# A change to a kernel

A Trainium2 kernel in raw Bass. Each change is traced through the code before it is run; then its result is given, and at the end why.

## The inputs

From the reference program:

~~~python
D_MODEL = 1024
BATCH = 1
SEQ = 1024
DEPTH = 1
DEC_BATCH = 8
DEC_SEQ = 16
PAST_LEN = 512
CHUNK = 64
RET_HEADS = 4
RET_DK = D_MODEL // RET_HEADS
RET_DV = D_MODEL // RET_HEADS
HG_DK = 128
HG_HEADS = D_MODEL // HG_DK
HG_DV = D_MODEL // HG_HEADS
HG_BLOCK = 16
D_FF = 4 * D_MODEL
ROPE_BASE = 10000.0
EPS = 1e-6
RET_QK = RET_HEADS * RET_DK
RET_V = RET_HEADS * RET_DV
HG_QK = HG_HEADS * HG_DK
HG_V = HG_HEADS * HG_DV
IN_SIZES = (RET_QK, RET_QK, RET_V, RET_V, HG_QK, HG_QK, HG_V, HG_V, D_MODEL, D_MODEL)
D_IN = RET_QK * 2 + RET_V * 2 + HG_QK * 2 + HG_V * 2 + D_MODEL * 2
kernel_name = 'retnet_hgrn2_gated_parallel_stream'
_drawn_inputs = setup_inputs
def setup_inputs(seed: int = 0) -> dict:
    key = jax.random.key(seed)
    ks = jax.random.split(key, 16)
    f32 = jnp.float32
    nrm = lambda k, shape, s: jax.random.normal(k, shape, f32) * s
    return {
        'x_prompt': nrm(ks[0], (BATCH, SEQ, D_MODEL), 1.0),
        'x_sample': nrm(ks[1], (DEC_BATCH, DEC_SEQ, D_MODEL), 1.0),
        'state_ret': nrm(ks[2], (DEPTH, DEC_BATCH, RET_HEADS, RET_DK, RET_DV), 0.5),
        'state_hgrn': nrm(ks[3], (DEPTH, DEC_BATCH, HG_HEADS, HG_DK, HG_DV), 0.5),
        'lb_logits': nrm(ks[4], (DEPTH + 1, HG_QK), 0.5),
        'w_in': nrm(ks[5], (DEPTH, D_MODEL, D_IN), D_MODEL ** -0.5),
        'w_a': nrm(ks[6], (DEPTH, RET_V, D_MODEL), RET_V ** -0.5),
        'w_b': nrm(ks[7], (DEPTH, HG_V, D_MODEL), HG_V ** -0.5),
        'w_out': nrm(ks[8], (DEPTH, D_MODEL, D_MODEL), D_MODEL ** -0.5),
        'w_up': nrm(ks[9], (DEPTH, D_MODEL, D_FF), D_MODEL ** -0.5),
        'w_down': nrm(ks[10], (DEPTH, D_FF, D_MODEL), D_FF ** -0.5),
        'g_pre_mix': 1.0 + nrm(ks[11], (DEPTH, D_MODEL), 0.05),
        'g_post_mix': 1.0 + nrm(ks[12], (DEPTH, D_MODEL), 0.05),
        'g_pre_ffn': 1.0 + nrm(ks[13], (DEPTH, D_MODEL), 0.05),
        'g_post_ffn': 1.0 + nrm(ks[14], (DEPTH, D_MODEL), 0.05),
    }
def setup_inputs(seed=0):
    import zlib
    import numpy as np
    out = dict(_drawn_inputs(seed))
    spreads = {}
    factors = {}
    for name, (base, spread) in spreads.items():
        noise = np.random.default_rng([zlib.crc32(name.encode()), seed]).standard_normal(out[name].shape)
        drawn = base * np.exp(spread * noise) if base else spread * noise
        out[name] = __import__('jax').numpy.asarray(drawn.astype(out[name].dtype))
    for name, factor in factors.items():
        out[name] = (out[name] * factor).astype(out[name].dtype)
    return out
~~~

## The kernel

This version passes the check below. Parts that the changes do not touch are left out, as marked.

~~~python
import concourse.bass as bass
from concourse import mybir
from contextlib import ExitStack
F32 = mybir.dt.float32
F32R = mybir.dt.float32r
U32 = mybir.dt.uint32
ALU = mybir.AluOpType
ACT = mybir.ActivationFunctionType
P = 128
D = 1024
KT = D // P
TP = 1024
NS, TS = 8, 16
T = TP + NS * TS
NT = T // P
NTP = TP // P
CH = T // 3
NC = 3
TPC = NT // NC
RH, RD = 4, 256
HH, HD = 8, 128
FF = 4 * D
DIN = 10 * D
LEV = 7
LEVS = 4
PAST = 512
EPS = 1e-6
RET_SLOTS = 8 * NC
HG_BLOCKS = 5
HG_SLOTS = HG_BLOCKS * NC
RA = 8
HA = 3
R_NORM = (12, 15, 18)
H_NORM = (8, 11, 13)
class Chain:
    def __init__(self, eng, sem):
        self.eng, self.sem, self.n = eng, sem, 0
    def __call__(self, ins):
        self.n += 1
        ins.then_inc(self.sem, 1)
        self.eng.wait_ge(self.sem, self.n)
    def reset(self):
        self.eng.sem_clear(self.sem)
        self.n = 0
def program(nc, a, o, scr):
    ctx = ExitStack()
    with ctx:
        def sem(name):
            return ctx.enter_context(nc.semaphore(name))
        def sb(name, shape, dt=F32, stack=ctx):
            return stack.enter_context(nc.sbuf_tensor(name, shape, dt))
# ... lines 52 to 54 left out
        OF = [sb(f"OF{i}", [P, D], F32, pf) for i in range(2)]
        pf.close()
        XH, XL = sb("XH", [P, KT, T], F32R), sb("XL", [P, KT, T], F32R)
        WRAW = [sb(f"WRAW{i}", [P, 1024]) for i in range(2)]
        WHI = [sb(f"WHI{i}", [P, KT, P], F32R) for i in range(2)]
        WLO = [sb(f"WLO{i}", [P, KT, P], F32R) for i in range(2)]
# ... lines 61 to 63 left out
        LB = sb("LB", [P, 2, HH])
        LBM = sb("LBM", [P, HH])
        LBC = sb("LBC", [P, 2, HH])
# ... lines 67 to 71 left out
        psum = [ctx.enter_context(nc.psum_tensor(f"bank{i}", [P, 512], F32)) for i in range(8)]
        PT, PSC, PRB, PO, PST = psum[3], psum[4], psum[5], psum[6], psum[7]
        p0 = ExitStack()
        XR = [sb(f"XR{i}", [P, D], F32, p0) for i in range(NT)]
        HR = [sb(f"HR{i}", [P, D], F32, p0) for i in range(2)]
        TM = [sb(f"TM{i}", [P, 4, P], F32, p0) for i in range(2)]
        SQJ = sb("SQJ", [P, D], F32, p0)
        p0.close()
        pa = ExitStack()
        ZST = [sb(f"ZST{i}", [P, T], F32, pa) for i in range(2)]
        KVT = [sb(f"KVT{i}", [P, 2, 256], F32, pa) for i in range(2)]
        ATT = [sb(f"ATT{i}", [P, P], F32, pa) for i in range(2)]
        SQ = sb("SQ", [P, 2, CH], F32, pa)
        SG = sb("SG", [P, 2, CH], F32, pa)
        MS = sb("MS", [P, TPC], F32, pa)
        RST = sb("RST", [P, TPC], F32, pa)
        DG = sb("DG", [P, TPC, P], F32, pa)
        UB = sb("UB", [P, 2, CH], F32, pa)
        ones = sb("ones", [P, P], F32, pa)
        MK = sb("MK", [P, LEV, 64], U32, pa)
        RM = sb("RM", [P, NS], F32, pa)
        pr = ExitStack()
        ZQ = sb("ZQ", [P, 2, T], F32, pr)
        ZK = sb("ZK", [P, 2, T], F32, pr)
        ZV = sb("ZV", [P, 2, T], F32, pr)
        ZG = [sb(f"ZG{i}", [P, 2, CH], F32, pr) for i in range(2)]
        QR = sb("QR", [P, 2, T], F32, pr)
        KR = sb("KR", [P, 2, T], F32, pr)
        QX = ZQ
        RTMP = sb("RTMP", [P, 2, CH], F32, pr)
        PTMP = sb("PTMP", [P, 2, CH], F32, pr)
        CS = sb("CS", [P, 2, T], F32, pr)
        HC = sb("HC", [P, 4 * P + 12], F32, pr)
        XI = HC[:, 0:2 * P].rearrange("p (a n) -> p a n", a=2)
        DM = HC[:, 2 * P:4 * P].rearrange("p (a n) -> p a n", a=2)
        ZETA, G128, G16 = (HC[:, 4 * P + i:4 * P + i + 1] for i in range(3))
        SR = sb("SR", [P, 2, RD], F32, pr)
        S8B = sb("S8B", [P, 4, 2, RD], F32, pr)
        S8A = ZK[:, :, :].rearrange("p a t -> p (a t)")[:, 0:4 * 2 * RD].rearrange("p (b d e) -> p b d e", b=4, d=2)
# ... lines 111 to 113 left out
        HZ = [sb(f"HZ{i}", [P, T], F32, ph) for i in range(4)]
        FG = HZ[1]
        KK, PP, RR = (sb(n, [P, T], F32, ph) for n in ("KK", "PP", "RR"))
        QP, KRH = (sb(n, [P, T], F32, ph) for n in ("QP", "KRH"))
        OH = QP
        QE = [sb(f"QE{i}", [P, LEV, CH // 2], F32, ph) for i in range(2)]
        KE = [sb(f"KE{i}", [P, LEV, CH], F32, ph) for i in range(2)]
        FT = sb("FT", [P, CH], F32, ph)
        SH = sb("SH", [P, HD], F32, ph)
        SH8 = sb("SH8", [P, NS, HD], F32, ph)
        KM8 = [(SQ, SG, UB)[b // 3][:, 1, (b % 3) * HD:(b % 3 + 1) * HD] for b in range(NS)]
        URAW = sb("URAW", [P, CH], F32, ph)
        UA = [[HZ[k // NC][:, k % NC * CH:(k % NC + 1) * CH] for k in range(KT - 1)] + [URAW[:, :]]] + \
# ... lines 127 to 130 left out
        MIX = sb("MIX", [P, KT, T], F32, pb)
# ... lines 132 to 135 left out
        MG = [sb(f"MG{i}", [P, T], F32, pb) for i in range(2)]
# ... lines 137 to 139 left out
        WOH, WOL = sb("WOH", [P, KT, D], F32R, pd), sb("WOL", [P, KT, D], F32R, pd)
# ... lines 141 to 147 left out
        GB = sb("GB", [P, D], F32, pd2)
        pd2.close()
        pe_ = ExitStack()
        UH, UL = sb("UH", [P, 4, T], F32R, pe_), sb("UL", [P, 4, T], F32R, pe_)
        ACC = sb("ACC", [P, NT, D], F32, pe_)
        WDH, WDL = sb("WDH", [P, 4, D], F32R, pe_), sb("WDL", [P, 4, D], F32R, pe_)
# ... lines 154 to 158 left out
        mm = sem("mm")
# ... lines 160 to 185 left out
        R, H = Heads("r"), Heads("h")
# ... lines 187 to 202 left out
        NRB = 10 * KT
        NB1 = NRB + 2 * KT
        W_OUT = NB1
        W_FFN = W_OUT + KT
        def half(n):
            return n // 2, n % 2
        def z_block(n):
            if n < 32:
                h, j = divmod(n, 8)
                return (j // 2) * D + h * RD + (j % 2) * P, n
            if n < 40:
                h, j = divmod(n - 32, 4)
                return (4 + j) * D + h * HD, n
            i, j = divmod(n - 40, HG_BLOCKS)
            if i < 6 and j < 4:
                return (4 + j) * D + (i + 2) * HD, 40 + 4 * i + j
            mi = i if i < 6 else 6 + (n - 70)
            return 8 * D + mi * P, 64 + mi
        def w_item(n):
            return n if n < NRB + KT else 2 * n - NRB - KT
        def w_row(k):
            return w_item(NRB + KT + k) + 1
        def w_src(w):
            if w < NRB:
                c = z_block(w)[0]
                return a["w_in"][0, :, c:c + P].rearrange("(k p) n -> p k n", p=P)
            if w < NRB + KT:
                c = (w - NRB) * P
                return a["w_a"][0, :, c:c + P].rearrange("(k p) n -> p k n", p=P)
            for k in range(KT):
                if w == w_row(k):
                    return a["w_out"][0, k * P:(k + 1) * P, :].rearrange("p (k n) -> p k n", n=P)
                if w == w_item(NRB + KT + k):
                    return a["w_b"][0, :, k * P:(k + 1) * P].rearrange("(k p) n -> p k n", p=P)
        def as_block(t):
            return t[:, :].rearrange("p (k n) -> p k n", k=KT)
        def row_bank(t, q):
            return psum[((7, 3) if t == 0 else (0, 1) if t % 2 else (2, 7))[q]]
        def plain(x):
            return x.bitcast(F32)
        def y_store(sp, t):
            sp.wait_ge(y_ok, t + 1)
            dst = o["y_p"][0, t * P:(t + 1) * P, :] if t < NTP else o["y_s"].rearrange("b t d -> (b t) d")
            sp.dma_start(dst, OF[t % 2][:, :]).then_inc(y_st[t % 2], 16)
        def ret_done(e):
            e.wait_ge(R.u_st, 16 * 3 * RH + 16)
            e.wait_ge(R.sr_st, 16 * RH + 16)
            for s in R.s8_st:
                e.wait_ge(s, 32 * RH + 16)
        def hg_done(e):
            e.wait_ge(H.u_st, 16 * 3 * HH + 16)
            e.wait_ge(H.sr_st, 16 * HH + 16)
            e.wait_ge(H.s8_st[0], 16 * HH + 16)
            for q in range(2):
                e.wait_ge(z_st[q], 16 * NRB // 2)
        block = ctx.enter_context(nc.Block())
        @block.sync
        def _(sp):
            def load_w(w):
                m, p = half(w)
                if w >= 2:
                    sp.wait_ge(w_lo, w - 1)
                sp.dma_start(as_block(WRAW[p]), w_src(w)).then_inc(w_raw[p], 16)
            def store_z(n):
                m, p = half(n)
                sp.wait_ge(ev, NC * n + NC)
                sp.dma_start(zs[z_block(n)[1]], ZST[p][:, :]).then_inc(z_st[p], 16)
            def z_stored(n):
                for q in (n, n - 1):
                    if q >= 0:
                        sp.wait_ge(z_st[q % 2], 16 * (q // 2 + 1))
            def rows(tt, dst, s):
                src = a["x_prompt"][0, tt * P:(tt + 1) * P, :] if tt < NTP else \
                    a["x_sample"].rearrange("b t d -> (b t) d")
                sp.dma_start(dst[:, :], src).then_inc(s, 16)
            def store_u(h, c):
                sp.wait_ge(H.u_ok, 3 * h + c + 2)
                sp.dma_start(us[KT + h, :, c * CH:(c + 1) * CH], UB[:, 0, :]).then_inc(H.u_st, 16)
# ... lines 281 to 300 left out
            for h in range(RH):
                for j in range(8):
# ... lines 303 to 305 left out
                    if j == 0:
                        z_stored(n - 1)
                        if h:
                            sp.wait_ge(R.o_ev, 9 * h + 1)
                            sp.wait_ge(R.u_ok, 3 * h + 1)
                            sp.wait_ge(R.st_ev, 16 * h + 1)
                        z = zs[8 * h:8 * h + 8].rearrange("(g e) p t -> g p e t", e=2)
                        sp.dma_start(HC[:, :], a["c_ret"][h]).then_inc(R.in_[3], 16)
# ... lines 314 to 320 left out
                        for d in range(2):
                            sp.dma_start(S8B[:, :, d, :], a["state_ret"][0, 4:8, h, d * P:(d + 1) * P, :]
                                         .rearrange("b p e -> p b e")).then_inc(R.s8_in[1], 16)
                        for c in range(2):
                            sp.dma_start(ZG[c][:, :, :], z[3][:, :, c * CH:(c + 1) * CH]).then_inc(R.g_in[c], 16)
                    if j == 2:
                        sp.wait_ge(R.k_ok, h + 1)
                        sp.wait_ge(R.q_ok, h + 1)
                        for d in range(2):
                            sp.dma_start(S8A[:, :, d, :], a["state_ret"][0, 0:4, h, d * P:(d + 1) * P, :]
                                         .rearrange("b p e -> p b e")).then_inc(R.s8_in[0], 16)
                    for c in range(NC):
                        if j == (4, 5, 7)[c]:
# ... lines 334 to 337 left out
                            sp.dma_start(us[2 * h:2 * h + 2, :, c * CH:(c + 1) * CH].rearrange("e p t -> p e t"),
                                         UB[:, :, :]).then_inc(R.u_st, 16)
                sp.wait_ge(R.st_ev, 16 * h + 9)
                sp.dma_start(o["ret_p"][0, 0, h].rearrange("(d p) e -> p d e", p=P), SR[:, :, :]).then_inc(R.sr_st, 16)
                sp.wait_ge(R.st_ev, 16 * h + 17)
                for g, t8 in enumerate((S8A, S8B[:, :, :, :])):
                    for d in range(2):
                        sp.dma_start(o["ret_s"][0, 4 * g:4 * g + 4, h, d * P:(d + 1) * P, :]
                                     .rearrange("b p e -> p b e"), t8[:, :, d, :]).then_inc(R.s8_st[g], 16)
            def load_q(h):
                for i in (1, 0, 2):
                    sp.dma_start(HZ[i][:, :], zs[32 + 4 * h + i]).then_inc(H.in_[i], 16)
            def load_ua():
                for i in range(2):
                    sp.dma_start(HZ[i][:, :].rearrange("p (k t) -> p k t", k=NC),
                                 us[NC * i:NC * i + NC, :, 0:CH].rearrange("k p t -> p k t")).then_inc(ua_in[0], 16)
                for k in (KT - 2, KT - 1):
                    sp.dma_start(UA[0][k], us[k, :, 0:CH]).then_inc(ua_in[0], 16)
                for c in (1, 2):
                    cs = slice(c * CH, (c + 1) * CH)
                    sp.dma_start(KE[c - 1][:, :, :], us[0:LEV, :, cs].rearrange("k p t -> p k t")).then_inc(ua_in[c], 16)
                    sp.dma_start(UA[c][LEV], us[LEV, :, cs]).then_inc(ua_in[c], 16)
# ... lines 360 to 362 left out
            for h in range(HH):
                for j in range(HG_BLOCKS):
# ... lines 365 to 367 left out
                    if j == 0:
# ... lines 369 to 373 left out
                        sp.dma_start(SH8[:, :, :], a["state_hgrn"][0, :, h].rearrange("b p e -> p b e"))\
                            .then_inc(H.s8_in[0], 16)
                    if j == HG_BLOCKS - 1:
                        sp.wait_ge(H.att, 9 * h + 10)
                        if h < HH - 1:
                            load_q(h + 1)
# ... lines 380 to 384 left out
                store_u(h, 2)
                sp.wait_ge(H.st_ev, 16 * h + 9)
                sp.dma_start(o["hg_p"][0, 0, h], SH[:, :]).then_inc(H.sr_st, 16)
                sp.wait_ge(H.st_ev, 16 * h + 17)
                sp.dma_start(o["hg_s"][0, :, h].rearrange("b p e -> p b e"), SH8[:, :, :]).then_inc(H.s8_st[0], 16)
            store_z(NRB - 1)
# ... lines 391 to 435 left out
            mlp_w(FF // 512 - 1, True)
            sp.wait_ge(mm, NC * NB1 + 12 * (FF // 512))
            for i in range(2):
                sp.wait_ge(x1_st[i], 16 * ((NT + 1 - i) // 2))
# ... lines 440 to 452 left out
        def _(pe):
            def norm_transpose(tt, src):
                b = 3 + 2 * (tt % 2)
                pe.wait_ge(n_hr, tt + 1)
                for g in range(2):
                    if tt >= 2:
                        pe.wait_ge(n_tm, 2 * (tt - 2) + g + 1)
                    for i in range(4):
                        k = 4 * g + i
                        last = pe.transpose(psum[b + g][:, i * P:(i + 1) * P], src[:, k * P:(k + 1) * P], ident[:, :])
                    last.then_inc(n_tp, 1)
            def gemm(n, m, p, c, first=False, w=None, part=range(KT)):
                if c == 0:
                    pe.wait_ge(w_lo, (n if w is None else w) + 1)
                if not first:
                    pe.wait_ge(ev, NC * (n - 1) + c + 1)
                s = slice(c * CH, (c + 1) * CH)
                for k in part:
                    pe.matmul(psum[c][:, 0:CH], WHI[p][:, k, :], XH[:, k, s], start=(k == 0), stop=False)
                    pe.matmul(psum[c][:, 0:CH], WHI[p][:, k, :], XL[:, k, s], start=False, stop=False)
                    last = pe.matmul(psum[c][:, 0:CH], WLO[p][:, k, :], XH[:, k, s], start=False, stop=(k == KT - 1))
                if part[-1] == KT - 1:
                    last.then_inc(mm, 1)
            for s in (R.rb, H.rb, R.st_full, H.st_full):
                pe.sem_inc(s, 1)
            pe.wait_ge(c_in, 48)
            for tt in range(NT):
                norm_transpose(tt, HR[tt % 2])
                if tt in (3, 6):
                    pe.wait_ge(n_xh, 2 * tt)
                    pe.wait_ge(n_xl, 2 * tt)
                    gemm(0, 0, 0, tt // 3 - 1, first=True, part=range(0, KT // 2))
# ... lines 485 to 495 left out
            def ret_a(h, t):
                s = slice(t * P, (t + 1) * P)
                if t == 0:
                    pe.wait_ge(R.in_[2], 16 * h + 16)
                    pe.wait_ge(R.q_ok, h + 1)
                    pe.wait_ge(R.k_ok, h + 1)
                    pe.wait_ge(R.kz8, 8 * h + 1)
                pe.wait_ge(R.kv, 9 * h + t + 1)
                for e in range(2):
                    pe.transpose(PT[:, e * P:(e + 1) * P], ZV[:, e, s], ident[:, :])
                for e in range(2):
                    last = pe.transpose(PT[:, (2 + e) * P:(3 + e) * P], KR[:, e, s], ident[:, :])
                last.then_inc(R.t_full, 1)
                pe.wait_ge(R.att, 9 * h + t + 1)
                pe.matmul(PSC[:, 0:P], KR[:, 0, s], QR[:, 0, s], start=True, stop=False)
                pe.matmul(PSC[:, 0:P], KR[:, 1, s], QR[:, 1, s], start=False, stop=True).then_inc(R.sc, 1)
            def ret_b(h, t):
                s = slice(t * P, (t + 1) * P)
                kv, at = KVT[t % 2], ATT[t % 2]
                pe.wait_ge(R.kv, 9 * h + t + 2)
                pe.wait_ge(R.att, 9 * h + t + 2)
                pe.wait_ge(R.o_ev, 9 * h + t + 1)
                pe.wait_ge(R.st_ev, 16 * h + t + 1)
                if t == NT - 1:
                    pe.wait_ge(R.s8_in[0], 32 * h + 32)
                    pe.wait_ge(R.s8_in[1], 32 * h + 32)
                for e in range(2):
                    es = slice(e * P, (e + 1) * P)
                    last = pe.matmul(PO[:, es], kv[:, 0, es], at[:, :], start=(e == 0), stop=(t == 0), skip_group_check=True)
                    if 0 < t < NT - 1:
                        for d in range(2):
                            last = pe.matmul(PO[:, es], SR[:, d, es], QX[:, d, s], start=False, stop=(d == 1), skip_group_check=True)
                    if t == NT - 1:
                        for b in range(NS):
                            st = S8A[:, b, :, :] if b < 4 else S8B[:, b - 4, :, :]
                            for d in range(2):
                                last = pe.matmul(PO[:, e * P + b * TS:e * P + (b + 1) * TS], st[:, d, es],
                                                 QX[:, d, TP + b * TS:TP + (b + 1) * TS],
                                                 start=False, stop=(b == NS - 1 and d == 1), skip_group_check=True)
                last.then_inc(R.o_full, 1)
                if t < NT - 1:
                    for d in range(2):
                        last = pe.matmul(PST[:, d * RD:(d + 1) * RD], kv[:, 1, d * P:(d + 1) * P], kv[:, 0, :],
                                         start=(d == 0), stop=(d == 1), skip_group_check=True)
                    last.then_inc(R.st_full, 1)
                    return
                for b in range(NS):
                    bank = (PST, PRB)[b % 2]
                    pe.wait_ge(R.kz8, 8 * h + b + 2)
                    if b == 1:
                        pe.wait_ge(R.w_ok, 3 * h + 3)
                    if b >= 2:
                        pe.wait_ge(R.st_ev, 16 * h + 8 + b)
                    for d in range(2):
                        last = pe.matmul(bank[:, d * RD:(d + 1) * RD], KZ8[b % 2][:, d * P:(d + 1) * P], kv[:, 0, :],
                                         start=(d == 0), stop=(d == 1), skip_group_check=True)
                    last.then_inc(R.st_full, 1)
            def head_sum(K, h, c, ne):
                pe.wait_ge(K.sq, 3 * h + c + 1)
                pe.wait_ge(K.w_ok, 3 * h + c + 1)
                if c == 2:
                    pe.wait_ge(K.st_ev, 16 * h + 17)
                for r in range(TPC):
                    for e in range(ne):
                        last = pe.matmul(PRB[:, r:r + 1], SQ[:, e, r * P:(r + 1) * P], ones[:, 0:1],
                                         start=(e == 0), stop=(e == ne - 1))
                last.then_inc(K.rb, 1)
            def head_spread(K, h, c):
                pe.wait_ge(K.dg, 3 * h + c + 1)
                pe.matmul(PRB[:, 0:CH], ones[:, :], DG[:, :, :].rearrange("p r t -> p (r t)"),
                          start=True, stop=True).then_inc(K.rbb, 1)
            with pe.Fori(0, RH) as h:
                for s in range(RET_SLOTS):
                    j, c = divmod(s, NC)
                    gemm(8 + 8 * h + j, 4 + 4 * h + j // 2, j % 2, c)
                    for i in range(NC):
                        if s == R_NORM[i]:
                            head_sum(R, h, i, 2)
                        if s == R_NORM[i] + 1:
                            head_spread(R, h, i)
                    for t in range(NT):
                        if s == RA + t:
                            ret_a(h, t)
                        if s == RA + 1 + t:
                            ret_b(h, t)
            def hg_a(h, t):
                s = slice(t * P, (t + 1) * P)
                c, r = divmod(t, TPC)
                if t == 0:
                    pe.wait_ge(H.in_[2], 16 * h + 16)
                    pe.wait_ge(H.fk, h + 1)
                    pe.wait_ge(H.kz8, 8 * h + 1)
                if r == 0:
                    pe.wait_ge(H.q_ok, 3 * h + c + 1)
                    pe.wait_ge(H.k_ok, 3 * h + c + 1)
                pe.wait_ge(H.kv, 9 * h + t + 1)
                pe.wait_ge(H.att, 9 * h + t + 1)
                pe.transpose(PT[:, 0:P], HZ[2][:, s], ident[:, :])
                tr = pe.transpose(PT[:, P:2 * P], KRH[:, s], ident[:, :])
                if t == NT - 1:
                    tr.then_inc(H.t_full, 1)
                last = pe.matmul(PSC[:, 0:P], KK[:, s], HZ[0][:, s], start=True, stop=True, skip_group_check=True)
                kt = slice(r * P, (r + 1) * P)
                qt = slice(r * 64, (r + 1) * 64)
                for l in range(min(6, LEV if t < NT - 1 else LEVS)):
                    last = pe.matmul(PSC[:, P + 64 * l:P + 64 * (l + 1)], KE[c % 2][:, l, kt], QE[c % 2][:, l, qt],
                                     start=True, stop=True, skip_group_check=True)
                last.then_inc(H.sc, 1)
                if t < NT - 1:
                    last = pe.matmul(PT[:, 2 * P:2 * P + 64], KE[c % 2][:, 6, kt], QE[c % 2][:, 6, qt], start=True, stop=True)
                    last.then_inc(H.t_full, 1)
            def hg_b(h, t):
                s = slice(t * P, (t + 1) * P)
                kv, at = KVT[t % 2], ATT[t % 2]
                pe.wait_ge(H.kv, 9 * h + t + 2)
                pe.wait_ge(H.att, 9 * h + t + 2)
                pe.wait_ge(H.o_ev, 9 * h + t + 1)
                pe.wait_ge(H.st_ev, 16 * h + t + 1)
                if t == NT - 1:
                    pe.wait_ge(H.s8_in[0], 16 * h + 16)
                last = pe.matmul(PO[:, 0:P], kv[:, 0, 0:P], at[:, :], start=True, stop=(t == 0), skip_group_check=True)
                if 0 < t < NT - 1:
                    last = pe.matmul(PO[:, 0:P], SH[:, :], QP[:, s], start=False, stop=True, skip_group_check=True)
                if t == NT - 1:
                    for b in range(NS):
                        last = pe.matmul(PO[:, b * TS:(b + 1) * TS], SH8[:, b, :], QP[:, TP + b * TS:TP + (b + 1) * TS],
                                         start=False, stop=(b == NS - 1), skip_group_check=True)
                last.then_inc(H.o_full, 1)
                if t < NT - 1:
                    pe.matmul(PST[:, 0:P], kv[:, 1, 0:P], kv[:, 0, 0:P], start=True, stop=True).then_inc(H.st_full, 1)
                    return
                pe.wait_ge(H.kz8, 8 * h + 9)
                for b in range(NS):
# ... lines 629 to 632 left out
                    if b % 4 == 3:
                        last.then_inc(H.st_full, 1)
            pe.wait_ge(R.kv, 9 * RH + 1)
            pe.wait_ge(R.kz8, 8 * RH + 1)
            pe.wait_ge(R.att, 9 * RH + 1)
            pe.wait_ge(R.o_ev, 9 * RH + 1)
            pe.wait_ge(R.st_ev, 16 * RH + 1)
            pe.wait_ge(R.w_ok, 3 * RH + 1)
            def hg_pair(i):
# ... lines 642 to 675 left out
            def up(g, b, c):
                s = slice(c * CH, (c + 1) * CH)
                for k in range(KT):
                    pe.matmul(psum[c][:, 0:CH], WHI[b % 2][:, k, :], XH[:, k, s], start=(k == 0), stop=False)
                    pe.matmul(psum[c][:, 0:CH], WHI[b % 2][:, k, :], XL[:, k, s], start=False, stop=False)
                    last = pe.matmul(psum[c][:, 0:CH], WLO[b % 2][:, k, :], XH[:, k, s], start=False, stop=(k == KT - 1))
                last.then_inc(mm, 1)
            pe.wait_ge(w_lo, W_OUT + KT)
            pe.wait_ge(H.kv, 9 * HH + 1)
            pe.wait_ge(H.kz8, 8 * HH + 1)
            pe.wait_ge(H.att, 9 * HH + 1)
            pe.wait_ge(H.o_ev, 9 * HH + 1)
            pe.wait_ge(H.st_ev, 16 * HH + 1)
            pe.wait_ge(H.w_ok, 3 * HH + 1)
            for t in range(NT + 2):
# ... lines 691 to 719 left out
            pe.wait_ge(d_x1, NT)
            def mlp(g, first):
                for b in range(4):
                    pe.wait_ge(w_lo, W_FFN + 8 * g + 2 * b + 1)
# ... lines 724 to 749 left out
        def _(act):
            ch = Chain(act, act_ch)
            def copy(dst, src):
                return act.activation(dst, src, ACT.Copy)
            def whi(w, p, m, src, dst, free=None):
                act.wait_ge(w_raw[p], 16 * m + 16)
                if free is not None:
                    act.wait_ge(mm, free)
                copy(dst, src).then_inc(w_hi, 1)
            def whi_block(n, m, p, free=True):
                whi(n, p, m, as_block(WRAW[p]), WHI[p][:, :, :], 3 * n - 3 if free else None)
            def evac(n, m, p, c, first=False):
                act.wait_ge(mm, NC * n + c + 1)
                if c == 0 and not first:
                    act.wait_ge(z_st[p], 16 * m)
                copy(ZST[p][:, c * CH:(c + 1) * CH], psum[c][:, 0:CH]).then_inc(ev, 1)
            def norm_sq(tt, src, junk):
                if tt:
                    act.wait_ge(n_ss, tt)
                act.activation(junk[:, :], src[:, :], ACT.Square, accum_out=ssc[:, tt:tt + 1]).then_inc(n_ss, 1)
            def norm_xh(tt, tm, t):
                for g in range(2):
                    act.wait_ge(n_tm, 2 * tt + g + 1)
                    copy(XH[:, 4 * g:4 * g + 4, t * P:(t + 1) * P], tm[g][:, :, :]).then_inc(n_xh, 1)
            def first_sq(tt):
                act.wait_ge(x_in[tt], 16)
                norm_sq(tt, XR[tt], SQJ)
# ... lines 777 to 795 left out
            def block_slot(n, m, p, c):
                if c == 0:
                    mn, pn = (m, 1) if p == 0 else (m + 1, 0)
                    whi_block(n + 1, mn, pn)
                evac(n, m, p, c)
# ... lines 801 to 810 left out
            def kv_ret(h, t):
                act.wait_ge(R.t_full, 9 * h + t + 1)
                act.wait_ge(R.st_full, 16 * h + (t if t >= 2 else 1))
                if t == 0:
                    act.wait_ge(R.in_[3], 16 * h + 16)
                if t < NT - 1:
                    copy(KVT[t % 2][:, 0, :], PT[:, 0:RD])
                    act.activation(KVT[t % 2][:, 1, :], PT[:, RD:2 * RD], ACT.Copy, scale=ZETA).then_inc(R.kv, 1)
                else:
                    copy(KVT[t % 2][:, 0, :], PT[:, 0:RD]).then_inc(R.kv, 1)
            def kz_ret(h):
                for b in range(NS):
                    if b >= 2:
                        act.wait_ge(R.st_full, 16 * h + 8 + b)
                    act.activation(KZ8[b % 2][:, :], PT[:, RD:2 * RD], ACT.Copy,
                                   scale=HC[:, 4 * P + 3 + b:4 * P + 4 + b]).then_inc(R.kz8, 1)
            def head_sq(K, h, c, ne, src, gate, g_in, g_v):
                act.wait_ge(K.o_ev, 9 * h + TPC * c + TPC + 1)
                act.wait_ge(K.rb, 3 * h + c + 1)
                act.activation(SQ[:, 0:ne, :], src, ACT.Square).then_inc(K.sq, 1)
                act.wait_ge(g_in, g_v)
                act.wait_ge(K.u_ok, 3 * h + c + 1)
                act.activation(SG[:, 0:ne, :], gate, ACT.Sigmoid).then_inc(K.sg, 1)
            with act.Fori(0, RH) as h:
                for s in range(RET_SLOTS):
                    j, c = divmod(s, NC)
                    block_slot(8 + 8 * h + j, 4 + 4 * h + j // 2, j % 2, c)
                    for t in range(NT):
                        if s == RA + t:
                            kv_ret(h, t)
                        if s == RA + 1 + t:
                            act.wait_ge(R.o_full, 9 * h + t + 1)
                            copy(QX[:, :, t * P:(t + 1) * P],
                                 PO[:, 0:RD].rearrange("p (e t) -> p e t", e=2)).then_inc(R.o_ev, 1)
                            if t == NT - 1:
                                kz_ret(h)
                    for i in range(NC):
                        if s == R_NORM[i] - 1:
                            g_v = 32 * h + (16, 16, 32)[i]
                            if i == 1:
                                g_v = 16 * h + 16
                            head_sq(R, h, i, 2, QX[:, :, i * CH:(i + 1) * CH], ZG[i % 2][:, :, :], R.g_in[i % 2], g_v)
            ret_done(act)
            def kv_hg(h, t):
                act.wait_ge(H.t_full, 9 * h + t + 1)
                act.wait_ge(H.st_full, 10 * h + (t if t >= 2 else 1))
                if t < NT - 1:
                    copy(KVT[t % 2][:, :, 0:P], PT[:, 0:2 * P].rearrange("p (a d) -> p a d", a=2)).then_inc(H.kv, 1)
                else:
                    copy(KVT[t % 2][:, 0, 0:P], PT[:, 0:P]).then_inc(H.kv, 1)
            def kz_hg(h):
                for b in range(NS):
                    act.activation(KM8[b], PT[:, P:2 * P], ACT.Copy, scale=RM[:, b:b + 1]).then_inc(H.kz8, 1)
            act.wait_ge(c_in2, 48)
            def forget(h):
                act.wait_ge(H.in_[1], 16 * h + 16)
                act.activation(FG[:, :], HZ[1][:, :], ACT.Sigmoid).then_inc(H.f_ok, 1)
            def piece(i):
                c, k = divmod(i % (3 * KT), KT)
                cs = slice(c * CH, (c + 1) * CH)
                if i < 3 * KT:
                    act.wait_ge(ua_in[c], 32 if c else 64)
                    copy(XH[:, k, cs], UA[c][k]).then_inc(sp_hi, 1)
                else:
                    act.wait_ge(ur1_in[k], 16)
                    copy(XH[:, k, cs], UR1[:, k, cs]).then_inc(sp_hi, 1)
            def hg_pair(i, last):
                for u in range(2):
                    h = 2 * i + u
                    end = last and u == 1
                    for s in range(HG_SLOTS):
# ... lines 882 to 890 left out
                        if s > HA and s - HA - 1 < NT:
                            t = s - HA - 1
                            act.wait_ge(H.o_full, 9 * h + t + 1)
                            copy(OH[:, t * P:(t + 1) * P], PO[:, 0:P]).then_inc(H.o_ev, 1)
                        for x in range(NC):
                            if s == H_NORM[x] - 1:
# ... lines 897 to 908 left out
            def split_next(n):
                w = w_item(n + 1)
                whi(w, w % 2, w // 2, as_block(WRAW[w % 2]), WHI[(n + 1) % 2][:, :, :], 3 * n)
            split_next(NRB)
            for k in range(2 * KT):
# ... lines 914 to 923 left out
                if k == KT - 1:
                    for c in range(NC):
                        act.wait_ge(mm, NC * n + c + 1)
                        for x in range(KT):
                            piece(3 * KT + KT * c + x)
# ... lines 929 to 952 left out
            NG = FF // 512
            act.wait_ge(n_xl, 4 * NT)
            act.wait_ge(w_lo, W_FFN + 1)
            def mlp(g, last):
                w0 = W_FFN + 1 + 8 * g
                def split(i):
                    q = (W_FFN + 1 + i) % 2
                    m = (W_FFN + 1 + i) // 2 + 4 * g
                    if i % 2 == 0:
                        if i == 0:
                            act.wait_ge(dn, 18 * g + 1)
                        whi(w0 + i, q, m, WRAW[q][:, :], WDH[:, i // 2, :])
                    else:
                        b = (i // 2 + 1) % 4
                        whi(w0 + i, q, m, as_block(WRAW[q]), WHI[b % 2][:, :, :],
                            NC * (NB1 + 4 * g + i // 2))
                for b in range(4):
                    for c in range(NC):
# ... lines 971 to 974 left out
                        x = NC * b + c
                        act.wait_ge(mm, NC * NB1 + 12 * g + x + 1)
                        if x >= 2:
                            act.wait_ge(f_t2, 12 * g + x - 1)
# ... lines 979 to 986 left out
            mlp(NG - 1, True)
            act.wait_ge(mm, NC * NB1 + 12 * NG)
            for t in range(NT):
                act.wait_ge(dn_ev, 18 * (NG - 1) + 2 * t + 3)
# ... lines 991 to 994 left out
        def _(dve):
            ch = Chain(dve, dve_ch)
            def wlo(w, src, hi, lo):
                dve.wait_ge(w_hi, w + 1)
                dve.tensor_tensor(lo, src, plain(hi), ALU.subtract).then_inc(w_lo, 1)
            def wlo_block(n, p):
                wlo(n, as_block(WRAW[p]), WHI[p][:, :, :], WLO[p][:, :, :])
            def norm_ms(tt):
                dve.wait_ge(n_ss, tt + 1)
                dve.tensor_scalar(msc[:, tt:tt + 1], ssc[:, tt:tt + 1], 1.0 / D, EPS, ALU.mult, ALU.add).then_inc(n_ms, 1)
            def norm_row(tt, src, dst):
                dve.wait_ge(n_rs, tt + 1)
                if tt >= 2:
                    dve.wait_ge(n_tp, 2 * (tt - 2) + 2)
                dve.tensor_scalar(dst[:, :], src[:, :], rsc[:, tt:tt + 1], None, ALU.mult).then_inc(n_hr, 1)
            def norm_cols(tt, tm, which, t):
                b = 3 + 2 * (tt % 2)
# ... lines 1012 to 1051 left out
            def norm_sum(K, h, c, width):
                dve.wait_ge(K.rb, 3 * h + c + 2)
                dve.tensor_scalar(MS[:, :], PRB[:, 0:TPC], 1.0 / width, EPS, ALU.mult, ALU.add).then_inc(K.ms, 1)
                dve.wait_ge(K.rs, 3 * h + c + 1)
                dve.tensor_tensor(DG[:, :, :], ident[:, :].unsqueeze(1).to_broadcast([P, TPC, P]),
                                  RST[:, :].unsqueeze(2).to_broadcast([P, TPC, P]), ALU.mult).then_inc(K.dg, 1)
            def gated(K, h, c, ne, src):
                dve.wait_ge(K.gt, 3 * h + c + 1)
                dve.wait_ge(K.rbb, 3 * h + c + 1)
                dve.tensor_tensor(SG[:, 0:ne, :], SG[:, 0:ne, :],
                                  PRB[:, 0:CH].unsqueeze(1).to_broadcast([P, ne, CH]), ALU.mult).then_inc(K.w_ok, 1)
                dve.wait_ge(K.w_ok, 3 * h + c + 2)
                dve.wait_ge(K.u_st, 48 * h + 16 * c + 16)
                dve.tensor_tensor(UB[:, 0:ne, :], SG[:, 0:ne, :], src, ALU.mult).then_inc(K.u_ok, 1)
# ... lines 1066 to 1081 left out
            def rotate_k0(c):
                s = slice(c * CH, (c + 1) * CH)
                dve.tensor_tensor(RTMP[:, 0, :], ZK[:, 0, s], CS[:, 0, s], ALU.mult)
                ch(dve.tensor_tensor(RTMP[:, 1, :], ZK[:, 1, s], CS[:, 1, s], ALU.mult))
                ch(dve.tensor_tensor(KR[:, 0, s], RTMP[:, 0, :], RTMP[:, 1, :], ALU.subtract))
            dve.wait_ge(c_in2, 48)
            with dve.Fori(0, RH) as h:
                for s in range(RET_SLOTS):
# ... lines 1090 to 1108 left out
                    for t in range(NT):
                        if s == RA + t:
                            dve.wait_ge(R.sc, 9 * h + t + 1)
                            dve.wait_ge(R.st_full, 16 * h + (t if t >= 2 else 1))
                            dve.tensor_tensor(ATT[t % 2][:, :], PSC[:, 0:P], DM[:, t // NTP, :], ALU.mult).then_inc(R.att, 1)
                        if s == RA + 1 + t and t < NT - 1:
                            dve.wait_ge(R.st_full, 16 * h + t + 2)
                            pst = PST[:, :].rearrange("p (d e) -> p d e", d=2)
                            if t == 0:
                                dve.wait_ge(R.sr_st, 16 * h + 16)
                                dve.tensor_copy(SR[:, :, :], pst).then_inc(R.st_ev, 1)
                            else:
                                dve.wait_ge(R.st_ev, 16 * h + t + 1)
                                dve.scalar_tensor_tensor(SR[:, :, :], SR[:, :, :], G128, pst, ALU.mult, ALU.add)\
                                   .then_inc(R.st_ev, 1)
                        if s == RA + 1 + t and t == NT - 1:
                            dve.wait_ge(R.s8_in[0], 32 * h + 32)
                            dve.wait_ge(R.s8_in[1], 32 * h + 32)
                            for b in range(NS):
                                st = S8A[:, b, :, :] if b < 4 else S8B[:, b - 4, :, :]
                                dve.wait_ge(R.st_full, 16 * h + b + 10)
                                dve.scalar_tensor_tensor(st, st, G16, (PST, PRB)[b % 2][:, :].rearrange(
                                    "p (d e) -> p d e", d=2), ALU.mult, ALU.add).then_inc(R.st_ev, 1)
                ch.reset()
            def prep_q(h, c, part):
                s = slice(c * CH, (c + 1) * CH)
                if part == 0:
# ... lines 1136 to 1163 left out
            def forget(h):
                dve.wait_ge(H.f_ok, h + 1)
                ch(dve.tensor_scalar(FG[:, :], FG[:, :], LBC[:, 1, bass.ds(h, 1)], LBC[:, 0, bass.ds(h, 1)],
                                     ALU.mult, ALU.add))
                ch(dve.tensor_scalar(KK[:, :], FG[:, :], -1.0, 1.0, ALU.mult, ALU.add))
                dve.sem_inc(H.fk, 1)
                dve.wait_ge(H.in_[0], 16 * h + 16)
            def piece(i):
                dve.wait_ge(sp_hi, i + 1)
                c, k = divmod(i % (3 * KT), KT)
                cs = slice(c * CH, (c + 1) * CH)
                src = UA[c][k] if i < 3 * KT else UR1[:, k, cs]
                dve.tensor_tensor(XL[:, k, cs], src, plain(XH[:, k, cs]), ALU.subtract).then_inc(sp_lo, 1)
# ... lines 1177 to 1236 left out
            def split_next(n):
                w, p = w_item(n + 1), (n + 1) % 2
                wlo(w, as_block(WRAW[w % 2]), WHI[p][:, :, :], WLO[p][:, :, :])
# ... lines 1240 to 1288 left out
            NG = FF // 512
            dve.sem_inc(dn_ev, 1)
            def finish(t):
                dve.wait_ge(y_ss, t + 1)
                dve.tensor_scalar(yms[:, t:t + 1], yss[:, t:t + 1], 1.0 / D, EPS, ALU.mult, ALU.add).then_inc(y_ms, 1)
                dve.wait_ge(y_rs, t + 1)
                if t >= 2:
                    dve.wait_ge(y_st[t % 2], 16 * (t // 2))
                dve.wait_ge(x1_in[t % 2], 16 * (t // 2 + 1))
                dve.wait_ge(gb_in, 32)
                ch(dve.scalar_tensor_tensor(OF[t % 2][:, :], ACC[:, t, :], yrs[:, t:t + 1], GF[:, :], ALU.mult, ALU.mult))
                dve.tensor_tensor(OF[t % 2][:, :], OF[t % 2][:, :], X1F[t % 2][:, :], ALU.add).then_inc(y_ok, 1)
            def mlp(g, last):
                w0 = W_FFN + 1 + 8 * g
                def split(i):
                    q = (W_FFN + 1 + i) % 2
                    if i % 2 == 0:
                        wlo(w0 + i, WRAW[q][:, :], WDH[:, i // 2, :], WDL[:, i // 2, :])
                    else:
                        b = (i // 2 + 1) % 4
                        wlo(w0 + i, as_block(WRAW[q]), WHI[b % 2][:, :, :], WLO[b % 2][:, :, :])
# ... lines 1310 to 1341 left out
            def rsqrt(dst, src, n=1):
                e = mhalf[:, :] if n == 1 else mhalf[:, :].to_broadcast([P, n])
                return pool.tensor_tensor(dst, src, e, ALU.pow)
# ... lines 1345 to 1348 left out
            def gate(K, h, c, ne, g):
                pool.wait_ge(K.sg, 3 * h + c + 1)
                pool.tensor_tensor(SG[:, 0:ne, :], SG[:, 0:ne, :], g, ALU.mult).then_inc(K.gt, 1)
                pool.wait_ge(K.ms, 3 * h + c + 2)
                if c:
                    pool.wait_ge(K.dg, 3 * h + c)
                rsqrt(RST[:, :], MS[:, :], TPC).then_inc(K.rs, 1)
# ... lines 1356 to 1397 left out
            def hg_head(h, last):
                prep_k(h, 1)
                pool.wait_ge(H.att, 9 * h + 4)
                prep_k(h, 2)
                for c in range(NC):
                    gate(H, h, c, 1, HZ[3][:, c * CH:(c + 1) * CH].unsqueeze(1))
                if not last:
                    pool.wait_ge(H.fk, h + 2)
                    pool.wait_ge(H.att, 9 * h + 10)
                    prep_k(h + 1, 0)
                ch.reset()
# ... lines 1409 to 1430 left out
_INS = ["x_prompt", "x_sample", "state_ret", "state_hgrn", "w_in", "w_a", "w_b", "w_out", "w_up", "w_down",
        "g_post_mix", "g_post_ffn"]
_OUTS = [("y_p", (1, TP, D)), ("y_s", (NS, TS, D)), ("ret_p", (1, 1, RH, RD, RD)), ("hg_p", (1, 1, HH, HD, HD)),
# ... lines 1434 to 1462 left out
def kernel(**inputs):
# ... lines 1464 to 1474 left out
    for name, x in data.items():
        arrays[f"in_{name}"] = x
        a[name] = nc.dram_tensor(f"in_{name}", x.shape, _mybir.dt.from_np(x.dtype), kind="ExternalInput").ap()
    for name, shape in _OUTS:
        o[name] = nc.dram_tensor(f"out_{name}", shape, _mybir.dt.float32, kind="ExternalOutput").ap()
    scr = {n: nc.dram_tensor(f"scratch_{n}", s, _mybir.dt.float32, kind="Internal").ap()
# ... lines 1481 to 1485 left out
~~~

## The check

Each version is built for the chip and then run in the instruction-level simulator with its race detector on. The run must end, and the outputs must be finite and agree with the reference within bounds. A version can fail by a data race, a semaphore race, a deadlock, NaN or inf, wrong values, a read of memory that it has not written, or a refusal by the build. The simulator fills memory that was never written with NaN and refuses most reads of bytes that still belong to an earlier tile. The race detector takes semaphore waits and drains, with what follows from them, as order. Queue order serves between TensorE's matmuls and transposes, except in the row-tile case below; on another engine it does not order a compute instruction's write after an earlier compute instruction's read, whatever the distance. It also counts as data races, when nothing orders them, two engines on one PSUM bank and 32-partition quadrant, reads included; two matmuls from different row tiles of one tiling mode into one bank and quadrant; and two Pool instructions in which different Q7 cores both read or both write the same 16 partitions, the cores being counted from each operand's start partition. A wait on an engine's compute instruction covers its earlier compute instructions. Most reads of SBUF or PSUM bytes last written under another tensor's name are refused, padding included.

## Change 1, to the kernel above

~~~diff
--- before.py
+++ after.py
@@ -461,7 +461,7 @@
                         k = 4 * g + i
                         last = pe.transpose(psum[b + g][:, i * P:(i + 1) * P], src[:, k * P:(k + 1) * P], ident[:, :])
                     last.then_inc(n_tp, 1)
-            def gemm(n, m, p, c, first=False, w=None, part=range(KT)):
+            def gemm(n, m, p, c, first=False, w=None, part=range(KT), beside=None):
                 if c == 0:
                     pe.wait_ge(w_lo, (n if w is None else w) + 1)
                 if not first:
@@ -471,8 +471,10 @@
                     pe.matmul(psum[c][:, 0:CH], WHI[p][:, k, :], XH[:, k, s], start=(k == 0), stop=False)
                     pe.matmul(psum[c][:, 0:CH], WHI[p][:, k, :], XL[:, k, s], start=False, stop=False)
                     last = pe.matmul(psum[c][:, 0:CH], WLO[p][:, k, :], XH[:, k, s], start=False, stop=(k == KT - 1))
-                if part[-1] == KT - 1:
-                    last.then_inc(mm, 1)
+                    if k == KT - 1:
+                        last.then_inc(mm, 1)
+                    if beside:
+                        beside(k)
             for s in (R.rb, H.rb, R.st_full, H.st_full):
                 pe.sem_inc(s, 1)
             pe.wait_ge(c_in, 48)
@@ -516,29 +518,31 @@
                 pe.wait_ge(R.att, 9 * h + t + 2)
                 pe.wait_ge(R.o_ev, 9 * h + t + 1)
                 pe.wait_ge(R.st_ev, 16 * h + t + 1)
-                if t == NT - 1:
-                    pe.wait_ge(R.s8_in[0], 32 * h + 32)
-                    pe.wait_ge(R.s8_in[1], 32 * h + 32)
                 for e in range(2):
                     es = slice(e * P, (e + 1) * P)
                     last = pe.matmul(PO[:, es], kv[:, 0, es], at[:, :], start=(e == 0), stop=(t == 0), skip_group_check=True)
                     if 0 < t < NT - 1:
                         for d in range(2):
                             last = pe.matmul(PO[:, es], SR[:, d, es], QX[:, d, s], start=False, stop=(d == 1), skip_group_check=True)
-                    if t == NT - 1:
-                        for b in range(NS):
-                            st = S8A[:, b, :, :] if b < 4 else S8B[:, b - 4, :, :]
-                            for d in range(2):
-                                last = pe.matmul(PO[:, e * P + b * TS:e * P + (b + 1) * TS], st[:, d, es],
-                                                 QX[:, d, TP + b * TS:TP + (b + 1) * TS],
-                                                 start=False, stop=(b == NS - 1 and d == 1), skip_group_check=True)
                 last.then_inc(R.o_full, 1)
-                if t < NT - 1:
-                    for d in range(2):
-                        last = pe.matmul(PST[:, d * RD:(d + 1) * RD], kv[:, 1, d * P:(d + 1) * P], kv[:, 0, :],
-                                         start=(d == 0), stop=(d == 1), skip_group_check=True)
-                    last.then_inc(R.st_full, 1)
-                    return
+                for d in range(2):
+                    last = pe.matmul(PST[:, d * RD:(d + 1) * RD], kv[:, 1, d * P:(d + 1) * P], kv[:, 0, :],
+                                     start=(d == 0), stop=(d == 1), skip_group_check=True)
+                last.then_inc(R.st_full, 1)
+            def stream_out(h, b, e):
+                st = S8A[:, b, :, :] if b < 4 else S8B[:, b - 4, :, :]
+                if b == 0 and e == 0:
+                    pe.wait_ge(R.o_ev, 9 * h + NT)
+                    pe.wait_ge(R.s8_in[0], 32 * h + 32)
+                    pe.wait_ge(R.s8_in[1], 32 * h + 32)
+                for d in range(2):
+                    pe.matmul(PO[:, e * P + b * TS:e * P + (b + 1) * TS], st[:, d, e * P:(e + 1) * P],
+                              QX[:, d, TP + b * TS:TP + (b + 1) * TS], start=(b + d + e == 0), stop=False,
+                              skip_group_check=True)
+            def ret_b8(h):
+                kv, at = KVT[0], ATT[0]
+                pe.wait_ge(R.kv, 9 * h + NT + 1)
+                pe.wait_ge(R.st_ev, 16 * h + NT)
                 for b in range(NS):
                     bank = (PST, PRB)[b % 2]
                     pe.wait_ge(R.kz8, 8 * h + b + 2)
@@ -550,6 +554,12 @@
                         last = pe.matmul(bank[:, d * RD:(d + 1) * RD], KZ8[b % 2][:, d * P:(d + 1) * P], kv[:, 0, :],
                                          start=(d == 0), stop=(d == 1), skip_group_check=True)
                     last.then_inc(R.st_full, 1)
+                    stream_out(h, b, 1)
+                pe.wait_ge(R.att, 9 * h + NT + 1)
+                for e in range(2):
+                    es = slice(e * P, (e + 1) * P)
+                    last = pe.matmul(PO[:, es], kv[:, 0, es], at[:, :], start=False, stop=True, skip_group_check=True)
+                last.then_inc(R.o_full, 1)
             def head_sum(K, h, c, ne):
                 pe.wait_ge(K.sq, 3 * h + c + 1)
                 pe.wait_ge(K.w_ok, 3 * h + c + 1)
@@ -567,7 +577,8 @@
             with pe.Fori(0, RH) as h:
                 for s in range(RET_SLOTS):
                     j, c = divmod(s, NC)
-                    gemm(8 + 8 * h + j, 4 + 4 * h + j // 2, j % 2, c)
+                    gemm(8 + 8 * h + j, 4 + 4 * h + j // 2, j % 2, c,
+                         beside=(lambda b: stream_out(h, b, 0)) if s == RA + NT else None)
                     for i in range(NC):
                         if s == R_NORM[i]:
                             head_sum(R, h, i, 2)
@@ -577,7 +588,7 @@
                         if s == RA + t:
                             ret_a(h, t)
                         if s == RA + 1 + t:
-                            ret_b(h, t)
+                            ret_b(h, t) if t < NT - 1 else ret_b8(h)
             def hg_a(h, t):
                 s = slice(t * P, (t + 1) * P)
                 c, r = divmod(t, TPC)
@@ -818,8 +829,8 @@
                     act.activation(KVT[t % 2][:, 1, :], PT[:, RD:2 * RD], ACT.Copy, scale=ZETA).then_inc(R.kv, 1)
                 else:
                     copy(KVT[t % 2][:, 0, :], PT[:, 0:RD]).then_inc(R.kv, 1)
-            def kz_ret(h):
-                for b in range(NS):
+            def kz_ret(h, streams):
+                for b in streams:
                     if b >= 2:
                         act.wait_ge(R.st_full, 16 * h + 8 + b)
                     act.activation(KZ8[b % 2][:, :], PT[:, RD:2 * RD], ACT.Copy,
@@ -839,11 +850,13 @@
                         if s == RA + t:
                             kv_ret(h, t)
                         if s == RA + 1 + t:
+                            if t == NT - 1:
+                                kz_ret(h, range(2, NS))
                             act.wait_ge(R.o_full, 9 * h + t + 1)
                             copy(QX[:, :, t * P:(t + 1) * P],
                                  PO[:, 0:RD].rearrange("p (e t) -> p e t", e=2)).then_inc(R.o_ev, 1)
-                            if t == NT - 1:
-                                kz_ret(h)
+                    if s == RA + NT - 1:
+                        kz_ret(h, range(2))
                     for i in range(NC):
                         if s == R_NORM[i] - 1:
                             g_v = 32 * h + (16, 16, 32)[i]
~~~

### Trace

1. The hunks in order.
 - `gemm` gains `beside`. It puts the `mm` increment on the k = 7 matmul and calls `beside(k)` after each k.
 - `ret_b` loses its t = 8 branches: the `s8_in` waits, the S8A/S8B products into PO, and the early `return`.
 - `stream_out(h, b, e)` is new. It waits on `o_ev` and both `s8_in`, reads S8A/S8B and QX, and writes PO.
 - `ret_b8(h)` is new. It interleaves the PST/PRB state products (`st_full`) with `stream_out(h, b, 1)`, then adds the kv/at product and increments `o_full`.
 - The retention loop passes `beside` at s = 17 and calls `ret_b8` there.
 - ACT splits `kz_ret`: streams 0 and 1 go at the end of slot 16, and streams 2 to 7 go in slot 17 before the copy out of PO.

2. `gemm` counts. For `range(0, 4)` k never reaches 7, so there is no `mm` increment, as before. For `range(KT)` the k = 7 WLO matmul increments once, as before. At s = 17, j = 5 and c = 2, so the product goes to psum[2]. `beside(7)` comes after the increment, and PO is psum[6]. The count holds, and ACT's evacuation of slot 17 does not depend on the streams.

3. PO accumulation bits. Does `start=(b + d + e == 0)` leave later columns wrong?
 - The first matmul (b = 0, d = 0, e = 0) clears the bits of the whole bank, on all quadrants of its 128-partition output, and overwrites columns 0..15.
 - b = 0, d = 1 accumulates there. b = 1 columns 16..31 find clear bits, overwrite at d = 0 and add at d = 1. b = 7 fills 112..127.
 - e = 1 then fills 128..255 the same way, and the kv/at products with `start=False` add onto both halves.
 - The Trainium skill's PSUM page states this rule: without the first flag, a matmul adds where the bit is set and overwrites where it is clear. No other group opens in PO between these. The values are right if the operands are.

4. When may PO be overwritten? `stream_out(h, 0, 0)` waits `o_ev` ≥ 9h + 9. The counter starts at 1 (`ret_b(0, 0)` waits 1) and gains one per tile, so after tile 7 it reads 9h + 9. That evacuation is in ACT slot 16. The PE reaches the wait in slot 17, so PO is free and no cycle arises. The QX columns 1024..1151 are next overwritten by the tile 8 copy, behind `o_full` ≥ 9h + 9, which comes after every stream product. This closes.

5. Arrival of the states. Each `s8_in` receives two DMAs of 16 per head. The waits for 32h + 32 ask for the full count of both DMAs and precede the first read of S8A or S8B. Later calls follow on the same queue. This closes.

6. ACT's split, taken for h = 0.
 - In slot 16 the t loop first copies tile 7, then `kv_ret(8)` waits `t_full` ≥ 9, then `kz_ret` writes KZ8[0] and KZ8[1] from PT. `kz8` goes from 1 to 3.
 - PE b = 0 waits 2, b = 1 waits 3 and b = 2 waits 4. ACT produces b = 2 after `st_full` ≥ 10, which is the increment after the stream 0 product. b = 7 needs 15, the increment of stream 5.
 - For the next head, `kv_ret(8)`'s `t_full` wait covers the earlier PE reads of KZ8. The definition of KZ8 is not printed, so no aliasing is claimed.
 - Do ACT and PE block each other? `kz_ret(2..7)` precedes the `o_full` wait, and `ret_b8` raises `o_full` only after all streams. The order matches and closes.

7. PE against DVE counters. `st_ev` starts at 1 and reaches 16h + 9 after tiles 0 to 7. `ret_b8` waits 16h + 9. Stream b = 2 waits 16h + 10, given by DVE's update of stream 0; b = 7 waits 16h + 15, given by stream 5. PRB at b = 1 still waits `w_ok` ≥ 3h + 3, after the reads of the c = 1 spread. `att` ≥ 9h + 10 comes from DVE slot 16. No deadlock shows.

8. Who writes the states that `stream_out` reads? DVE at slot 17:
 `dve.wait_ge(R.st_full, 16 * h + b + 10)`, then `dve.scalar_tensor_tensor(st, st, G16, ...)`, which writes all 256 columns of both d halves of S8A[:, b] or S8B[:, b - 4].
 In `ret_b8` the order on the PE is the state product of stream b, `last.then_inc(R.st_full, 1)`, then `stream_out(h, b, 1)`, which reads `st[:, d, 128:256]`. Does anything hold DVE until that read is done?
 - For h = 0, b = 0, the state product raises `st_full` from 9 to 10. DVE waits for exactly 10, so it may start writing S8A[:, 0, :, :]. The PE issues the two e = 1 matmuls after that increment, reading S8A[:, 0, d, 128:256].
 - Before the change every product reading the states preceded the increment on the PE queue, so the wait covered them. Now it covers only the e = 0 reads from slot 17's gemm.
 - Does the PE wait on DVE instead? At b = 0 no wait stands between the increment and the read. The wait on `st_ev` at b = 2 comes later and asks for DVE's stream 0 update, which orders nothing about the earlier read.
 - Middle trip b = 4: `st_full` becomes 14, DVE waits 14 and writes S8B[:, 0], and the PE then reads S8B[:, 0, d, 128:256]. Last trip b = 7: `st_full` becomes 17, DVE waits 17 and writes S8B[:, 3], against the e = 1 read after it.
 - DVE's other printed waits here are the two `s8_in` waits, long satisfied, and none is on `o_full`. The read and the write are unordered in all eight trips.

9. The remaining reads. The final kv/at products read KVT[0] and ATT[0]. Their next writers wait on `t_full` and `sc` of the next head, later on the PE queue, so the reads are covered. DMA stores of the states wait `st_ev` ≥ 16h + 17, which follows DVE's writes. Reloads of S8A and S8B come behind partly omitted waits, which step 8's finding does not need.

10. Weighing. The counters balance, PO's bits work out and no cycle is visible. The fault is the PE's e = 1 read of S8A/S8B against DVE's in-place decay update, released by an `st_full` increment that precedes the read. It is missing order on every schedule, first met at h = 0, b = 0. Decayed values could also leak into the samples' outputs, but a race detector meets the unordered pair first. The forecast is a data race.

Verdict before the run: it fails with a data race (chance of passing: 3 in 100).

### Result

The version failed with a data race.

~~~text
RaceCondition: Single-core race (core 0)
WRITE(ZK) without proper synchronization with prior op READ(ZK) which is PE instruction #1227, but this WRITE is only synchronized with PE instructions through #1226.
Prior Instruction I-2200 :  PE Matmult out=[dt.float32@bank6_set+128:[[512, 128], [1, 16]]] in=[dt.float32@ZQ_set+1024:[[2304, 128], [1, 16]], dt.float32@ZK_set+128:[[2304, 128], [1, 128]]] start_tensor_calc=False stop_tensor_calc=False tile_size=(128, 128) tile_position=(0, 0) 
Current Instruction I-8966 : DVE TensorScalarPtr wait:S[r_st_full]>=R[DVE_tmp_8963] out=[dt.float32@ZK_set:[[2304, 128], [1, 512]]] in=[dt.float32@ZK_set:[[2304, 128], [1, 512]], dt.float32@HC_set+514:[[524, 128], [1, 1]], dt.float32@bank7_set:[[512, 128], [1, 512]]] op0=AluOpType.mult reverse0=False op1=AluOpType.add reverse1=False apply_transpose=False is_tensor_scalar_addr=False is_scalar_tensor_tensor=True is_tensor_tensor_scan=False negate_second_output=False  update:S[r_st_ev]++1
~~~

## Trying a fix

Step 8 of the trace found this. The prior PE Matmult #1227 reads `ZK_set+128`, which is S8A stream 0, d = 0, e = 1. DVE's in-place update writes `ZK_set` after the `r_st_full` wait, which reaches only PE #1226.

~~~diff
--- before.py
+++ after.py
@@ -551,9 +551,9 @@
                     if b >= 2:
                         pe.wait_ge(R.st_ev, 16 * h + 8 + b)
+                    stream_out(h, b, 1)
                     for d in range(2):
                         last = pe.matmul(bank[:, d * RD:(d + 1) * RD], KZ8[b % 2][:, d * P:(d + 1) * P], kv[:, 0, :],
                                          start=(d == 0), stop=(d == 1), skip_group_check=True)
                     last.then_inc(R.st_full, 1)
-                    stream_out(h, b, 1)
                 pe.wait_ge(R.att, 9 * h + NT + 1)
                 for e in range(2):
~~~

Each stream's e = 1 reads now precede the state product whose `st_full` increment releases DVE on S8A[:, b] or S8B[:, b - 4], so that wait covers both halves. No counter changes. `stream_out` with e = 1 adds no wait, so no cycle arises, and PO's first matmul still comes in slot 17's gemm. The remaining risk is an alias of KZ8, whose definition is left out, now that ACT writes streams 0 and 1 earlier. Chance of passing: 87 in 100.

The patched version passed the check.

The run confirms that moving `stream_out(h, b, 1)` ahead of the state product cures the fault in the simulator; the patched version was not run on a chip. The change stays whole. The calls no longer stand between trip b's state product and trip b + 1's `kz8` and `st_ev` waits, which gives up their possible overlap with those waits. The head of the loop body, before the waits, would by the code keep it. The forecast's KZ8 doubt rested on a left-out line, and no error came of it.

## Why change 1 failed

The deciding rule is the check's own: a semaphore wait covers an engine's instructions only up to the one that increments. Before the change, every product that reads S8A or S8B preceded the tile 8 `st_full` increments, so DVE's existing wait covered them all.

The Trainium skill's overview calls unsynchronized concurrent access to one memory a real hazard between engines, so results on a chip can be wrong: samples' outputs could use states already decayed and updated. How often this happens was not measured.

The trace in hindsight. The forecast was right, and step 8 decided it. One claim in step 2 is false: ACT's evacuation of slot 17 does depend on the streams, because `beside(0)` to `beside(6)`, with the waits on `o_ev` and both `s8_in` in `beside(0)`, stand before the k = 7 matmul that increments `mm`. This did no harm, since the patched version keeps that placement and passes. The patched version settles the doubts of steps 3, 4, 6 and 7 for the simulator: PO with a single `start`, the `o_ev` wait, the split of `kz_ret`, and the mutual waits of PE, ACT and DVE all pass, though the e = 1 products now come earlier in their trips. Step 6 left KZ8's definition open and step 9 left the reloads of S8A and S8B partly to unprinted waits; neither carried the finding.

To carry over. When reads are moved or interleaved in a loop whose increment releases an in-place update on another engine, check for each trip that every read that needs the old bytes stands, on the reader's queue, no later than the instruction whose increment the updating engine waits for, or is covered by another wait of that engine before its update.
